# A change to a kernel

A Trainium2 kernel in Tile. Each change is traced through the code before it is run; then its result is given, and at the end why.

## The inputs

From the reference program:

~~~python
D_MODEL = 1024
BATCH = 1
SEQ = 256
DEPTH = 2
N_A_LAYERS = DEPTH // 2
N_B_LAYERS = DEPTH - N_A_LAYERS
N_DENSE_LAYERS = (DEPTH + 1) // 2
N_MOE_LAYERS = DEPTH // 2
SB_HEADS = 16
SB_HEAD_DIM = D_MODEL // SB_HEADS
DIFF_HEADS = 8
DIFF_HEAD_DIM = D_MODEL // (2 * DIFF_HEADS)
DIFF_V_DIM = 2 * DIFF_HEAD_DIM
LAMBDA_INIT_STD = 0.1
ROPE_THETA = 500000.0
ROPE_DIM = DIFF_HEAD_DIM // 4
D_FF_DENSE = 2816
N_EXPERTS = 8
TOP_K = 2
D_FF_EXPERT = 3584
BLOCK = 128
RMS_EPS = 1e-5
kernel_name = "yoco_stickbreaking_diffattn_moe_trunk"
_drawn_inputs = setup_inputs
def setup_inputs(seed: int = 0) -> dict:
    key = jax.random.key(seed)
    ks = jax.random.split(key, 24)
    f32 = jnp.float32
    D = D_MODEL
    def w(k, shape, fan_in):
        return jax.random.normal(k, shape, f32) * (fan_in ** -0.5)
    def gain(k, shape):
        return 1.0 + 0.02 * jax.random.normal(k, shape, f32)
    kv_width = 2 * DIFF_HEADS * DIFF_HEAD_DIM + DIFF_HEADS * DIFF_V_DIM
    return {
        "x": jax.random.normal(ks[0], (BATCH, SEQ, D), f32),
        "sb_norm_g": gain(ks[1], (N_A_LAYERS, D)),
        "sb_w_qkv": w(ks[2], (N_A_LAYERS, D, 3 * SB_HEADS * SB_HEAD_DIM), D),
        "sb_w_o": w(ks[3], (N_A_LAYERS, SB_HEADS * SB_HEAD_DIM, D), SB_HEADS * SB_HEAD_DIM),
        "kv_norm_g": gain(ks[4], (D,)),
        "diff_w_kv": w(ks[5], (D, kv_width), D),
        "diff_norm_g": gain(ks[6], (N_B_LAYERS, D)),
        "diff_w_q": w(ks[7], (N_B_LAYERS, D, 2 * DIFF_HEADS * DIFF_HEAD_DIM), D),
        "diff_lambda_q1": LAMBDA_INIT_STD * jax.random.normal(ks[8], (N_B_LAYERS, DIFF_HEAD_DIM), f32),
        "diff_lambda_k1": LAMBDA_INIT_STD * jax.random.normal(ks[9], (N_B_LAYERS, DIFF_HEAD_DIM), f32),
        "diff_lambda_q2": LAMBDA_INIT_STD * jax.random.normal(ks[10], (N_B_LAYERS, DIFF_HEAD_DIM), f32),
        "diff_lambda_k2": LAMBDA_INIT_STD * jax.random.normal(ks[11], (N_B_LAYERS, DIFF_HEAD_DIM), f32),
        "diff_subln_g": gain(ks[12], (N_B_LAYERS, DIFF_V_DIM)),
        "diff_w_o": w(ks[13], (N_B_LAYERS, DIFF_HEADS * DIFF_V_DIM, D), DIFF_HEADS * DIFF_V_DIM),
        "ffn_norm_g": gain(ks[14], (DEPTH, D)),
        "dense_w_gate_up": w(ks[15], (N_DENSE_LAYERS, D, 2 * D_FF_DENSE), D),
        "dense_w_down": w(ks[16], (N_DENSE_LAYERS, D_FF_DENSE, D), D_FF_DENSE),
        "moe_w_router": w(ks[17], (N_MOE_LAYERS, D, N_EXPERTS), D),
        "moe_w_gate_up": w(ks[18], (N_MOE_LAYERS, N_EXPERTS, D, 2 * D_FF_EXPERT), D),
        "moe_w_down": w(ks[19], (N_MOE_LAYERS, N_EXPERTS, D_FF_EXPERT, D), D_FF_EXPERT),
        "final_norm_g": gain(ks[20], (D,)),
    }
def setup_inputs(seed=0):
    import zlib
    import numpy as np
    out = dict(_drawn_inputs(seed))
    spreads = {}
    factors = {'diff_norm_g': 2.787,
     'diff_lambda_k1': 8.0,
     'diff_lambda_q2': 8.0,
     'final_norm_g': 8.721,
     'diff_subln_g': 3.769}
    for name, (base, spread) in spreads.items():
        noise = np.random.default_rng([zlib.crc32(name.encode()), seed]).standard_normal(out[name].shape)
        drawn = base * np.exp(spread * noise) if base else spread * noise
        out[name] = __import__('jax').numpy.asarray(drawn.astype(out[name].dtype))
    for name, factor in factors.items():
        out[name] = (out[name] * factor).astype(out[name].dtype)
    return out
~~~

## The kernel

This version passes the check below. Parts that the changes do not touch are left out, as marked.

~~~python
import math
from contextlib import ExitStack
import numpy as np
import concourse.bass as bass
import concourse.tile as tile
from concourse import mybir
from concourse._compat import with_exitstack
F32 = mybir.dt.float32
F32R = mybir.dt.float32r
I32 = mybir.dt.int32
AF = mybir.ActivationFunctionType
ALU = mybir.AluOpType
AX = mybir.AxisListType
PSUM = bass.MemoryType.PSUM
D = 1024
S = 256
FF = 2816
NE = 8
FE = 3584
EPS = 1e-5
LAMBDA_INIT = 0.8 - 0.6 * math.exp(-0.3)
BIG = 2.0 ** 100
RAW_BUFS = 9
SPLIT_BUFS = 4
_WIDTHS = [("ident", 128), ("mask_a", 128), ("mask_b", 128), ("neg_tri", 128), ("neg_one", 128), ("before", 128),
           ("one", 128), ("slots", 256), ("cos", 32), ("sin", 32), ("less", 64)]
_COLS, _at = {}, 0
for _n, _w in _WIDTHS:
    _COLS[_n] = (_at, _w)
    _at += _w
N_CONST = _at
N_EXACT = _COLS["slots"][0]
def make_consts():
    c = np.zeros((128, N_CONST), np.float32)
    def put(name, a):
        lo, w = _COLS[name]
        c[:, lo:lo + w] = np.broadcast_to(a, (128, w))
    i = np.arange(128)
    put("ident", np.eye(128))
    put("mask_a", np.where(i[:, None] < i[None, :], 0.0, -BIG))
    put("mask_b", np.where(i[None, :] <= i[:, None], 0.0, -BIG))
    put("neg_tri", np.where(i[:, None] >= i[None, :], -1.0, 0.0))
    put("neg_one", -1.0)
    put("one", 1.0)
    put("before", i[:, None] < i[None, :])
    put("slots", np.arange(256)[None, :])
    inv = np.float32(500000.0) ** (-np.arange(0, 16, 2, dtype=np.float32) / np.float32(16))
    ang = np.arange(S, dtype=np.float32)[:, None] * inv[None, :].astype(np.float32)
    cos, sin = np.cos(ang), np.sin(ang)
    put("cos", np.concatenate([cos, cos], 1).reshape(2, 128, 16).transpose(1, 0, 2).reshape(128, 32))
    put("sin", np.concatenate([-sin, sin], 1).reshape(2, 128, 16).transpose(1, 0, 2).reshape(128, 32))
    e = np.arange(NE)
    put("less", (e[None, :] < e[:, None]).reshape(1, 64))
    return c
class Clockwork:
    def __init__(self):
        self.now, self.n, self.due = 0, 0, []
    def later(self, steps, fn, *a):
        self.at(self.now + steps, fn, *a)
    def at(self, step, fn, *a):
        self.due.append((step, self.n, fn, a))
        self.n += 1
    def tick(self):
        self.now += 1
        ready = sorted(x[:2] + (k,) for k, x in enumerate(self.due) if x[0] <= self.now)
        for _, n, _ in ready:
            k = next(k for k, x in enumerate(self.due) if x[1] == n)
            _, _, fn, a = self.due.pop(k)
            fn(*a)
    def flush(self):
        while self.due:
            self.tick()
class Stream:
    def __init__(self, nc, raws, parts, items):
        self.nc, self.raws, self.parts, self.items = nc, raws, parts, items
        self.raw, self.split = {}, {}
        self.loaded = self.done = self.used = 0
    def start(self, n=RAW_BUFS):
        while self.loaded < min(n, len(self.items)):
            self._load()
    def _load(self):
        if self.loaded < len(self.items):
            ap = self.items[self.loaded][0]
            t = self.raws.tile([128, ap.shape[1], ap.shape[2]], F32, name="raw")
            self.nc.sync.dma_start(t, ap)
            self.raw[self.loaded] = t
            self.loaded += 1
    def _split(self):
# ... lines 89 to 97 left out
        hi = self.parts.tile([128, a, b], F32R, name="w_hi")
        lo = self.parts.tile([128, a, b], F32R, name="w_lo")
# ... lines 100 to 106 left out
    def next(self, ahead=SPLIT_BUFS - 1):
        while self.done < min(self.used + 1 + ahead, 2 * len(self.items)):
            self._split()
        self.used += 1
        return self.split.pop(self.used - 1)
@with_exitstack
def trunk(ctx: ExitStack, tc: tile.TileContext, a, cst, out, dbg=None):
# ... lines 114 to 116 left out
    consts = ctx.enter_context(tc.tile_pool(name="consts", bufs=1))
    raws = ctx.enter_context(tc.tile_pool(name="raws", bufs=RAW_BUFS))
    parts = ctx.enter_context(tc.tile_pool(name="parts", bufs=SPLIT_BUFS))
    work = Clockwork()
    def up(w, col, width=512):
        v = w[:, col:col + width].rearrange("(c p) f -> p c f", p=128)
        n = 2048 // width
        return [(v[:, k:k + n], False) for k in range(0, 8, n)]
    def down(w, row, rows, by_column):
        v = w[row:row + rows].rearrange("(c p) f -> p c f", p=128)
        if by_column and rows == 512:
            return [(v[:, :, n * 512:(n + 1) * 512], False) for n in range(2)]
        return [(v[:, k:k + 2], by_column) for k in range(0, rows // 128, 2)]
    wqkv, wo_a = a["sb_w_qkv"][0], a["sb_w_o"][0]
    wkv, wq, wo_b = a["diff_w_kv"], a["diff_w_q"][0], a["diff_w_o"][0]
# ... lines 132 to 134 left out
    def o_loads(w):
        v = w.rearrange("(c p) f -> p c f", p=128)
        return [(v[:, 2 * k:2 * k + 2], k == 3) for k in range(4)]
# ... lines 138 to 152 left out
    def moe_items():
        r = []
        order = [(e, f) for e in range(NE) for f in range(0, FE, 512)]
        for k in range(len(order) + 1):
            if k < len(order):
                e, f = order[k]
                r += up(egu[e], f) + up(egu[e], FE + f)
            if k:
                e, f = order[k - 1]
                r += down(ed[e], f, 512, False)
        return r
    items += moe_items()
    h = consts.tile([128, 2, D], F32)
    ident = consts.tile([128, 128], F32)
    C = consts.tile([128, N_CONST - N_EXACT], F32)
    R = consts.tile([128, N_EXACT], F32R)
    gcol = consts.tile([128, 64], F32)
    half_neg = consts.tile([128, 16], F32)
    lam = consts.tile([128, 4], F32)
    wr_r = consts.tile([128, 8, 2, NE], F32R)
    pos = consts.tile([128, 2, NE], F32)
    rg = consts.tile([128, 2, NE, 2], F32)
    most_i = consts.tile([128, 1], I32)
    rms = ctx.enter_context(tc.tile_pool(name="rms", bufs=2))
    xtp = ctx.enter_context(tc.tile_pool(name="xt", bufs=2))
    layer_a = ExitStack()
    qk = layer_a.enter_context(tc.tile_pool(name="qk_a", bufs=2))
    sc = layer_a.enter_context(tc.tile_pool(name="sc_a", bufs=2))
    early = sc.tile([128, 384], F32, name="e")
    grow, grow0 = early[:64, :128], early[:32, 128:256]
    wr = early[:, 256:320].rearrange("p (c e) -> p c e", e=NE)
    def const(name):
        lo, w = _COLS[name]
        return R[:, lo:lo + w] if lo < N_EXACT else C[:, lo - N_EXACT:lo - N_EXACT + w]
    def twice(name):
        return const(name).rearrange("p (a b) -> p a b", a=1).to_broadcast([128, 2, 128])
    nc.vector.memset(early[:64, :256], 0.0)
    nc.vector.memset(half_neg, -0.5)
    x_in = a["x"][0].rearrange("(t p) d -> p t d", p=128)
    W = Stream(nc, raws, parts, items)
# ... lines 193 to 204 left out
    W.start(3)
    nc.gpsimd.dma_start(R, cst[:, :N_EXACT])
    nc.sync.dma_start(C, cst[:, N_EXACT:])
    W.start()
    nc.scalar.preload_act_table_set("natural_log_exp_and_others")
    nc.gpsimd.dma_start(wr, a["moe_w_router"][0].rearrange("(c p) e -> p c e", p=128))
    def late_consts():
        p = zt()
        nc.tensor.transpose(p[:, :64], grow, ident[:64, :64])
        nc.vector.tensor_copy(gcol[:, 8:], p[:, 8:64])
        nc.scalar.copy(wr_r[:, :, 0], wr)
        nc.vector.tensor_tensor(wr_r[:, :, 1], wr, wr_r[:, :, 0].bitcast(F32), op=ALU.subtract)
    def rsqrt(dst, ss, n, width):
        m = rms.tile([128, 16], F32, name="ms")
        nc.vector.tensor_scalar(m[:, :n], ss, 1.0 / width, EPS, op0=ALU.mult, op1=ALU.add)
        nc.gpsimd.tensor_tensor(dst, m[:, :n], half_neg[:, :n], op=ALU.pow)
    def new_ss():
        return rms.tile([128, 2, 2], F32, name="ss")
    def squares(ss, n):
        for t in range(2):
            sq = rms.tile([128, 512], F32, name="sq", bufs=1)
            nc.scalar.activation(sq, h[:, t, n * 512:(n + 1) * 512], AF.Square, accum_out=ss[:, n, t:t + 1])
    def finish_scale(ss, r, rq=None):
        nc.vector.tensor_tensor(ss[:, 0], ss[:, 0], ss[:, 1], op=ALU.add)
        rsqrt(r, ss[:, 0], 2, D)
        if rq is not None:
            nc.vector.tensor_scalar(rq, r, 0.125, None, op0=ALU.mult)
    def new_r():
        return rms.tile([128, 2], F32, name="r"), rms.tile([128, 2], F32, name="rq")
    mm = ctx.enter_context(tc.tile_pool(name="mm", bufs=4, space=PSUM))
    zp = ctx.enter_context(tc.tile_pool(name="z", bufs=3, space=PSUM))
    op = ctx.enter_context(tc.tile_pool(name="o", bufs=1, space=PSUM))
    def zt():
        return zp.tile([128, 512], F32, name="z")
    def mt():
        return mm.tile([128, 512], F32, name="mm")
    def mm3(p, xh, xl, wh, wl, start, stop):
        nc.tensor.matmul(p, xh, wh, start=start, stop=False)
        nc.tensor.matmul(p, xh, wl, start=False, stop=False)
        nc.tensor.matmul(p, xl, wh, start=False, stop=stop)
    def split_t(ps, src, dsts, c0, scale):
# ... lines 246 to 250 left out
        for hi, lo, g in dsts:
            if g is None:
                nc.scalar.copy(hi[:, c0:c0 + 2], pv)
                nc.vector.tensor_tensor(lo[:, c0:c0 + 2], pv, hi[:, c0:c0 + 2].bitcast(F32), op=ALU.subtract)
                continue
            for c in range(2):
                col = gcol[:, g + scale * c:g + scale * c + 1]
                nc.scalar.activation(hi[:, c0 + c], pv[:, c], AF.Copy, scale=col)
                nc.vector.scalar_tensor_tensor(lo[:, c0 + c], pv[:, c], col, hi[:, c0 + c].bitcast(F32),
                                               op0=ALU.mult, op1=ALU.subtract)
    def to_t(nat, dst, t):
        p = mt().rearrange("p (c n) -> p c n", c=4)
        for c in range(4):
            nc.tensor.transpose(p[:, c], nat[:, t, c * 128:(c + 1) * 128], ident)
        if t:
            nc.vector.tensor_copy(dst[:, :, t * 128:(t + 1) * 128], p)
        else:
            nc.scalar.copy(dst[:, :, t * 128:(t + 1) * 128], p)
    def project(mm, xh, xl, width=512, nsub=4):
        ps = [mm.tile([128, 512], F32, name="mm") for _ in range(2)]
        a_n = 8 // nsub
        for s in range(nsub):
            wh, wl = W.next()
            for t in range(2):
                for k in range(a_n):
                    c = a_n * s + k
                    mm3(ps[t][:, :width], xh[:, c, t * 128:(t + 1) * 128], xl[:, c, t * 128:(t + 1) * 128],
                        wh[:, k], wl[:, k], c == 0, c == 7)
                work.tick()
        return ps
    def project_t(xh, xl, width=512, nsub=4):
        n_m, a_n = width // 128, 8 // nsub
        ps = [mt() for _ in range(n_m // 2)]
        for s in range(nsub):
            wh, wl = W.next()
            for m in range(n_m):
                p, cols = ps[m // 2][:, m % 2 * S:m % 2 * S + S], slice(m * 128, (m + 1) * 128)
                for k in range(a_n):
                    c = a_n * s + k
                    for n, (w, x) in enumerate(((wh, xh), (wh, xl), (wl, xh))):
                        nc.tensor.matmul(p, w[:, k, cols], x[:, c], start=c + m % 2 + n == 0, stop=c == 7 and n == 2,
                                         skip_group_check=True)
                if 2 * m % n_m == n_m - 2:
                    work.tick()
        return [p.rearrange("p (m n) -> p m n", m=2) for p in ps]
    def rows(r, dst):
        d = rms.tile([128, 512], F32, name="sq", bufs=1)
        for t in range(2):
            nc.vector.tensor_scalar(d[:, t * 128:(t + 1) * 128], ident, r[:, t:t + 1], None, op0=ALU.mult)
        def spread():
            p = zt()
            nc.tensor.matmul(p[:, :S], const("one").bitcast(F32), d[:, :S], start=True, stop=True)
            nc.scalar.copy(dst, p[:, :S])
        work.later(1, spread)
    def by_row(row):
        return row.rearrange("p (o n) -> p o n", o=1).to_broadcast([128, 2, S])
    def transpose_h(ps, dsts, half):
        for q in range(2):
            transpose_q(ps, dsts, 2 * half + q)
    def transpose_q(ps, dsts, q):
        c0 = 2 * q
        split_t(ps, lambda t, c: h[:, t, (c0 + c) * 128:(c0 + c + 1) * 128],
                [(hi, lo, g + c0) for hi, lo, g in dsts], c0, 1)
    def transpose_later(dsts, half):
        for q in range(2):
            work.later(2 + q, transpose_q, zt, dsts, 2 * half + q)
    def out_project(oh, ol, ready, between):
        ps = {(n, t): mt() for n in range(2) for t in range(2)}
        def products(n, t, c, wh, wl):
            mm3(ps[n, t], oh[:, c, t * 128:(t + 1) * 128], ol[:, c, t * 128:(t + 1) * 128], wh, wl, c == 0, c == 7)
# ... lines 321 to 337 left out
    def new_xt():
        return (xtp.tile([128, 8, S], F32R, name="x_hi"), xtp.tile([128, 8, S], F32R, name="x_lo"))
    with layer_a:
# ... lines 341 to 348 left out
        ss = new_ss()
# ... lines 350 to 352 left out
        rb = qk.tile([128, S], F32, name="rb", bufs=1)
# ... lines 354 to 356 left out
        def lambdas():
            v = rms.tile([128, 512], F32, name="sq", bufs=1)
            for k, n in enumerate(["q1", "k1", "q2", "k2"]):
                nc.gpsimd.dma_start(v[:, 64 * k:64 * k + 64], a[f"diff_lambda_{n}"].to_broadcast([128, 64]))
            def finish_lambdas():
                for k in range(2):
                    nc.vector.scalar_tensor_tensor(v[:, 256:320], v[:, 128 * k:128 * k + 64], 1.0,
                                                   v[:, 128 * k + 64:128 * k + 128], op0=ALU.mult, op1=ALU.mult,
                                                   accum_out=lam[:, k:k + 1])
                nc.scalar.activation(lam[:, :2], lam[:, :2], AF.Exp)
                nc.vector.tensor_tensor(lam[:, 2:3], lam[:, 1:2], lam[:, 0:1], op=ALU.subtract)
                nc.vector.tensor_scalar(lam[:, 3:4], lam[:, 2:3], -LAMBDA_INIT, None, op0=ALU.add)
            work.later(12, finish_lambdas)
        work.later(7, lambdas)
        def sb_heads(g, qT, kT, v, first, from_values):
            ws, zs, sps = {}, {}, {}
            ob = {}
            def scores(i):
# ... lines 375 to 380 left out
                nc.tensor.matmul(z[:, 128:256], k_[:, 128:], q_[:, 128:], start=False, stop=False,
                                 skip_group_check=True)
                nc.tensor.matmul(z[:, :256].rearrange("p (a b) -> p a b", a=2), const("ident"),
                                 twice("mask_a"), start=False, stop=False, skip_group_check=True)
                e = sc.tile([128, 384], F32, name="e")
                nc.scalar.activation(e, z[:, :384], AF.Abs)
                nc.scalar.activation(e, e, AF.Exp, scale=-1.0)
                nc.scalar.activation(e, e, AF.Ln, bias=1.0)
                nc.vector.scalar_tensor_tensor(e, z[:, :384], 0.0, e, op0=ALU.max, op1=ALU.add)
                hi, lo = sps[i] = [sc.tile([128, 384], F32R, name=f"sp_{n}") for n in ("hi", "lo")]
                nc.scalar.copy(hi, e)
                nc.vector.tensor_tensor(lo, e, hi.bitcast(F32), op=ALU.subtract)
            def weights(i):
                z, sp = zs.pop(i), sps.pop(i)
                for k in range(2):
                    nc.tensor.matmul(z[:, :384], const("neg_tri"), sp[k], start=False, stop=False, skip_group_check=True)
                    nc.tensor.matmul(z[:, 256:384], const("neg_one"), sp[k][:, 128:256], start=False, stop=bool(k),
                                     skip_group_check=True)
                w = ws[i] = qk.tile([128, 384], F32, name="w", bufs=9)
                nc.scalar.activation(w, z[:, :384], AF.Exp)
            def values(i):
                w = ws.pop(i)
                if i % 4 == 0:
                    ob[i // 4] = op.tile([128, 512], F32, name="o")
                r0 = 64 * (i % 2)
                o = ob[i // 4].rearrange("p (m n) -> p m n", m=2)[r0:r0 + 64, i // 2 % 2]
                c = slice(i * 64, (i + 1) * 64)
                w0 = w.rearrange("p (a n) -> p a n", n=128)[:, 0:3:2]
                nc.tensor.matmul(o.rearrange("p (a n) -> p a n", n=128), v[:, 0, c], w0, start=i % 4 < 2, stop=False,
                                 skip_group_check=True)
                nc.tensor.matmul(o[:, 128:], v[:, 1, c], w[:, 128:256], start=False, stop=True, skip_group_check=True)
            def finish(q):
                o = ob.pop(q).rearrange("p (m n) -> p m n", m=2)
                c = slice(4 * g + 2 * q, 4 * g + 2 * q + 2)
                nc.scalar.copy(oh[:, c], o)
                nc.vector.tensor_tensor(ol[:, c], o, oh[:, c].bitcast(F32), op=ALU.subtract)
                o_ready.add(2 * g + q)
            last = 0
            for i in range(8):
# ... lines 420 to 428 left out
        vs = [qk.tile([128, 2, 512], F32, name="v") for _ in range(2)]
        for g in range(2):
            qT = qk.tile([128, 4, S], F32, name="qT")
            kT = qk.tile([128, 4, S], F32, name="kT")
            for dst, scale in ((qT, 0.125), (kT, 1.0)):
                for m, p in enumerate(project_t(xh, xl)):
                    nc.vector.scalar_tensor_tensor(dst[:, 2 * m:2 * m + 2], p, scale, by_row(rb), op0=ALU.mult,
                                                   op1=ALU.mult)
            sb_heads(g, qT, kT, vs[g], base + 20 + 19 * g, base + 42 + 9 * g)
        for v in vs:
            ps = project(mm, xh, xl)
            nc.scalar.activation(v[:, 0], ps[0], AF.Copy, scale=r[:, 0:1])
            nc.vector.tensor_scalar(v[:, 1], ps[1], r[:, 1:2], None, op0=ALU.mult)
        x2 = new_xt()
        ss = new_ss()
        def after_a(n):
            transpose_later([x2 + (8,)], n)
            work.later(4, squares, ss, n)
        out_project(oh, ol, o_ready, after_a)
        xh, xl = x2
        nc.scalar.preload_act_table(AF.Silu)
    if "h1" in dbg:
        nc.sync.dma_start(dbg["h1"].rearrange("(t p) d -> p t d", p=128), h)
    with ExitStack() as st:
        fb = st.enter_context(tc.tile_pool(name="f_sb", bufs=2))
        r, _ = new_r()
        rb = fb.tile([128, S], F32, name="rb", bufs=1)
        work.later(6, finish_scale, ss, r)
        work.later(7, rows, r, rb)
        hts = {}
        def dense_down(k, after):
            ht, hl = hts.pop(k)
            n_c = f_chunks[k][1] // 128
            for n in range(2):
                ps = [mm.tile([128, 512], F32, name="mm") for _ in range(2)]
                for s in range(n_c // 2):
                    wh, wl = W.next()
                    for t in range(2):
                        for j in range(2):
                            c = 2 * s + j
                            mm3(ps[t], ht[:, c, t * 128:(t + 1) * 128], hl[:, c, t * 128:(t + 1) * 128],
                                wh[:, j], wl[:, j], c == 0, c == n_c - 1)
                        work.tick()
                for t in range(2):
                    hs = h[:, t, n * 512:(n + 1) * 512]
                    nc.vector.tensor_tensor(hs, ps[t], hs, op=ALU.add)
                after(n)
        n_f = len(f_chunks)
        xk, xq = new_xt(), []
        ss_b = new_ss()
        def after_f(n):
            transpose_later([tuple(xq) + (24,)], n)
            work.later(4, squares, ss_b, n)
        for k in range(n_f + 1):
            if k < n_f:
                n = f_chunks[k][1]
                nsub = 4 if n == 512 else 2
                sg = fb.tile([128, 4, S], F32, name="sg")
                ht = fb.tile([128, 4, S], F32R, name="ht_hi")
                hl = fb.tile([128, 4, S], F32R, name="ht_lo")
                hts[k] = (ht, hl)
                for m, p in enumerate(project_t(xh, xl, n, nsub)):
                    x = sg[:, 2 * m:2 * m + 2]
                    nc.vector.tensor_tensor(x, p, by_row(rb), op=ALU.mult)
                    nc.scalar.activation(x, x, AF.Silu)
                    nc.gpsimd.tensor_tensor(x, x, by_row(rb), op=ALU.mult)
                for m, p in enumerate(project_t(xh, xl, n, nsub)):
                    c = slice(2 * m, 2 * m + 2)
                    nc.vector.tensor_tensor(sg[:, c], p, sg[:, c], op=ALU.mult)
                    nc.scalar.copy(ht[:, c], sg[:, c])
                    nc.vector.tensor_tensor(hl[:, c], sg[:, c], ht[:, c].bitcast(F32), op=ALU.subtract)
# ... lines 500 to 502 left out
            if k:
                last = k == n_f
                dense_down(k - 1, after_f if last else lambda n: None)
    if "h2" in dbg:
        nc.sync.dma_start(dbg["h2"].rearrange("(t p) d -> p t d", p=128), h)
    attention = []
    with ExitStack() as st:
        qk = st.enter_context(tc.tile_pool(name="qk_b", bufs=2))
        sc = st.enter_context(tc.tile_pool(name="sc_b", bufs=2))
# ... lines 512 to 516 left out
        oT = []
        cos4 = const("cos").rearrange("p (t o n) -> p t o n", t=2, o=1)
        sin4 = const("sin").rearrange("p (t o n) -> p t o n", t=2, o=1)
        def to_rotary(ps, scale, dst):
            nat = qk.tile([128, 2, 512], F32, name="nat", bufs=1)
            nc.scalar.activation(nat[:, 0], ps[0], AF.Copy, scale=scale[:, 0:1])
            nc.vector.tensor_scalar(nat[:, 1], ps[1], scale[:, 1:2], None, op0=ALU.mult)
            x4 = nat.rearrange("p t (n d) -> p t n d", d=64)
            rot = sc.tile([128, 2, 8, 16], F32, name="rot", bufs=1)
            nc.vector.tensor_tensor(rot[:, :, :, :8], x4[:, :, :, 8:16],
                                    sin4[:, :, :, :8].to_broadcast([128, 2, 8, 8]), op=ALU.mult)
            nc.vector.tensor_tensor(rot[:, :, :, 8:], x4[:, :, :, :8],
                                    sin4[:, :, :, 8:].to_broadcast([128, 2, 8, 8]), op=ALU.mult)
            nc.vector.tensor_tensor(x4[:, :, :, :16], x4[:, :, :, :16],
                                    cos4.to_broadcast([128, 2, 8, 16]), op=ALU.mult)
            nc.vector.tensor_tensor(x4[:, :, :, :16], x4[:, :, :, :16], rot, op=ALU.add)
            for t in range(2):
                work.later(3 + t, to_t, nat, dst, t)
        tiles = (slice(0, 128), slice(128, 384))
        def diff_heads(g, qT, kT, v, first, from_values):
            es, zs, ws, ob, wts = {}, {}, {}, {}, {}
            def scores(i, j):
                if j == 0:
                    es[i] = ([sc.tile([128, 384], F32, name=f"e{k}", bufs=4 - 2 * k) for k in range(2)],
                             sc.tile([128, 4], F32, name="m"), sc.tile([128, 4], F32, name="s"))
# ... lines 542 to 545 left out
                nc.tensor.matmul(z[:, 128:384], q_[:, 128:], k_, start=False, stop=False, skip_group_check=True)
                nc.tensor.matmul(z.rearrange("p (a b) -> p a b", b=256)[:, :, :128], const("ident"),
                                 twice("mask_b"), start=False, stop=True,
                                 skip_group_check=True)
                zs[i, j] = z
            def maxima(i, j):
                for t in range(2):
                    nc.vector.tensor_reduce(es[i][1][:, 2 * j + t:2 * j + t + 1], zs[i, j][:, tiles[t]], axis=AX.X,
                                            op=ALU.max, negate=True)
            def exps(i, j):
                e, m, s = es[i]
                z = zs.pop((i, j))
                for t in range(2):
                    nc.scalar.activation(e[j][:, tiles[t]], z[:, tiles[t]], AF.Exp,
                                         bias=m[:, 2 * j + t:2 * j + t + 1], accum_out=s[:, 2 * j + t:2 * j + t + 1])
            def weights(i):
                e, _, s = es.pop(i)
                c = sc.tile([128, 4], F32, name="c")
                nc.vector.reciprocal(c, s)
                nc.vector.tensor_scalar(c[:, 2:], c[:, 2:], neg_lam, None, op0=ALU.mult)
                for t in range(2):
                    e0, e1 = e[0][:, tiles[t]], e[1][:, tiles[t]]
                    nc.vector.tensor_scalar(e1, e1, c[:, 2 + t:3 + t], None, op0=ALU.mult)
                    nc.vector.scalar_tensor_tensor(e0, e0, c[:, t:t + 1], e1, op0=ALU.mult, op1=ALU.add)
                ws[i] = e[0]
            def turn(i):
                w = ws.pop(i)
                z = tp_b()
                for c in range(3):
                    nc.tensor.transpose(z[:, c * 128:(c + 1) * 128], w[:, c * 128:(c + 1) * 128], ident)
                wt = wts[i] = qk.tile([128, 384], F32, name="wt", bufs=5)
                nc.scalar.copy(wt, z[:, :384])
            def values(i):
                w = wts.pop(i)
                if i % 2 == 0:
                    ob[i // 2] = op.tile([128, 512], F32, name="o")
                o = ob[i // 2].rearrange("p (t n) -> p t n", t=2)
                c, d = slice(i * 128, (i + 1) * 128), slice(i % 2 * 128, i % 2 * 128 + 128)
                nc.tensor.matmul(o[:, 0, d], w[:, :128], v[:, 0, c], start=i % 2 == 0, stop=True,
                                 skip_group_check=True)
                nc.tensor.matmul(o[:, 1, d], w[:, 128:256], v[:, 0, c], start=False, stop=False,
                                 skip_group_check=True)
                nc.tensor.matmul(o[:, 1, d], w[:, 256:384], v[:, 1, c], start=False, stop=True,
                                 skip_group_check=True)
            def finish(q):
                nat = qk.tile([128, 2, 256], F32, name="on")
                ro = sc.tile([128, 2, 2], F32, name="ro")
                o = ob.pop(q).rearrange("p (t n) -> p t n", t=2)
                for t in range(2):
                    sq = rms.tile([128, 512], F32, name="sq", bufs=1)
                    ss = sc.tile([128, 2], F32, name="oss")
                    nc.scalar.activation(sq[:, :256], o[:, t], AF.Square)
                    nc.vector.tensor_reduce(ss, sq[:, :256].rearrange("p (i d) -> p i d", d=128), axis=AX.X,
                                            op=ALU.add)
                    rsqrt(ro[:, t], ss, 2, 128)
                def scaled():
                    nc.vector.tensor_scalar(ro, ro, 1.0 - LAMBDA_INIT, None, op0=ALU.mult)
                    for t in range(2):
                        nc.vector.tensor_tensor(nat[:, t].rearrange("p (i d) -> p i d", d=128),
                                                o[:, t].rearrange("p (i d) -> p i d", d=128),
                                                ro[:, t, :, None].to_broadcast([128, 2, 128]), op=ALU.mult)
                def turn_o():
                    split_t(tp_b, lambda t, c: nat[:, t, c * 128:(c + 1) * 128], [(oT[0], oT[1], 32)], 4 * g + 2 * q, 0)
                    o_ready.add(2 * g + q)
                work.later(2, scaled)
                work.later(4, turn_o)
            last = 0
# ... lines 613 to 625 left out
        def tp_b():
            return mt() if work.now < base + 46 else zt()
        base = work.now
        vs = [qk.tile([128, 2, 512], F32, name="v") for _ in range(2)]
        for g in range(2):
            qT = qk.tile([128, 4, S], F32, name="qT")
            kT = qk.tile([128, 4, S], F32, name="kT")
# ... lines 633 to 637 left out
        for v in vs:
            ps = project(mm, *xk)
            nc.scalar.activation(v[:, 0], ps[0], AF.Copy, scale=r[:, 0:1])
            nc.vector.tensor_scalar(v[:, 1], ps[1], r[:, 1:2], None, op0=ALU.mult)
        attention.extend([st.pop_all()])
    xT = new_xt()
    ss = new_ss()
    hg, pls = [], []
    eb = None
    route = {}
    def after_b(n):
        nonlocal eb
        if n == 0:
            attention.pop().close()
            eb = ctx.enter_context(tc.tile_pool(name="expert", bufs=2))
            route["gn"] = eb.tile([128, 2, 512], F32, name="g", bufs=1)
            nc.gpsimd.dma_start(route["gn"].rearrange("p n d -> p (n d)"),
                                a["ffn_norm_g"][1:2].to_broadcast([128, D]))
        for q in range(2):
            work.later(2 - n + q, transpose_q, zt, [xT + (40,)], 2 * n + q)
        if n == 0:
            work.later(4, squares, ss, n)
    out_project(*oT, o_ready, after_b)
    nc.scalar.preload_act_table(AF.Silu)
# ... lines 662 to 665 left out
    def logits(n):
        if not pls:
            pls.append(op.tile([128, 512], F32, name="o"))
        p = pls[0]
        for t in range(2):
            for c in range(4 * n, 4 * n + 4):
                cols = slice(t * 128, (t + 1) * 128)
                nc.tensor.matmul(p[:, 16 * t:16 * t + 16], xT[0][:, c, cols],
                                 wr_r[:, c].rearrange("p k e -> p (k e)"), start=c == 0 and t == 0,
                                 stop=False, skip_group_check=True)
                nc.tensor.matmul(p[:, 16 * t:16 * t + 8], xT[1][:, c, cols], wr_r[:, c, 0], start=False,
                                 stop=c == 7, skip_group_check=True)
    def split_half(n):
        cols = slice(n * 512, (n + 1) * 512)
        for t in range(2):
            x = route.pop(t)
            nc.scalar.copy(hg_hi[:, t, cols], x)
            nc.vector.tensor_tensor(hg_lo[:, t, cols], x, hg_hi[:, t, cols].bitcast(F32), op=ALU.subtract)
    def times_gain(n):
        for t in range(2):
            route[t] = eb.tile([128, 512], F32, name="sge")
            nc.gpsimd.tensor_tensor(route[t], h[:, t, n * 512:(n + 1) * 512], route["gn"][:, n], op=ALU.mult)
    def small(name, shape, dtype=F32):
        route[name] = eb.tile(shape, dtype, name=name, bufs=1)
        return route[name]
    def choice():
        lg = small("lg", [128, 2, NE])
        pv = pls[0][:, :32].rearrange("p (t k e) -> p t k e", t=2, k=2)
        nc.vector.tensor_copy(lg, pv[:, :, 0])
        nc.vector.tensor_tensor(lg, pv[:, :, 1], lg, op=ALU.add)
        li = lg[:, :, :, None].to_broadcast([128, 2, NE, NE])
        lj = lg[:, :, None, :].to_broadcast([128, 2, NE, NE])
        gtr = small("gtr", [128, 2, NE, NE])
        eqr = small("eqr", [128, 2, NE, NE])
        less = const("less").rearrange("p (o i j) -> p o i j", o=1, i=NE).to_broadcast([128, 2, NE, NE])
        nc.vector.tensor_tensor(eqr, lj, li, op=ALU.is_equal)
        nc.vector.tensor_tensor(eqr, eqr, less, op=ALU.mult)
        nc.vector.tensor_tensor(gtr, lj, li, op=ALU.is_gt)
        nc.vector.tensor_tensor(gtr, gtr, eqr, op=ALU.add)
        rank = small("rank", [128, 2, NE])
        nc.vector.tensor_reduce(rank, gtr, axis=AX.X, op=ALU.add)
        nc.vector.tensor_scalar(small("sel", [128, 2, NE], F32R), rank, 2.0, None, op0=ALU.is_lt)
    def positions():
        sel = route["sel"]
        pc = zt()
        for t in range(2):
            o = pc[:, 8 * t:8 * t + 8]
            nc.tensor.matmul(o, const("before"), sel[:, t], start=t == 0, stop=not t, skip_group_check=True)
        nc.tensor.matmul(pc[:, 8:16], const("one"), sel[:, 0], start=False, stop=True, skip_group_check=True)
        for t in range(2):
            nc.tensor.matmul(pc[:, 16:24], const("one"), sel[:, t], start=False, stop=bool(t), skip_group_check=True)
        pos2 = pos.rearrange("p t e -> p (t e)")
        nc.vector.scalar_tensor_tensor(pos2, pc[:, :16], 1.0, sel.bitcast(F32).rearrange("p t e -> p (t e)"),
                                       op0=ALU.add, op1=ALU.mult)
        nc.vector.tensor_scalar(pos2, pos2, -1.0, None, op0=ALU.add)
        most = small("most", [128, 1])
        nc.vector.tensor_reduce(most, pc[:, 16:24], axis=AX.X, op=ALU.max)
        nc.vector.tensor_copy(most_i, most)
    def gates():
        lg, sel = route["lg"], route["sel"].bitcast(F32)
        for t in range(2):
            nc.vector.tensor_scalar(lg[:, t], lg[:, t], r[:, t:t + 1], None, op0=ALU.mult)
        top, tot = small("top", [128, 2]), small("tot", [128, 2])
        nc.vector.tensor_reduce(top, lg, axis=AX.X, op=ALU.max, negate=True)
        for t in range(2):
            nc.scalar.activation(lg[:, t], lg[:, t], AF.Exp, bias=top[:, t:t + 1])
        nc.scalar.preload_act_table(AF.Silu)
        nc.vector.tensor_tensor(lg, lg, sel, op=ALU.mult)
        nc.vector.tensor_reduce(tot, lg, axis=AX.X, op=ALU.add)
        nc.vector.reciprocal(tot, tot)
        for t in range(2):
            nc.vector.tensor_copy(rg[:, t, :, 0], r[:, t:t + 1].to_broadcast([128, NE]))
            nc.vector.tensor_scalar(rg[:, t, :, 1], lg[:, t], tot[:, t:t + 1], None, op0=ALU.mult)
    def gt():
        return zt()
    def tt():
        return mm.tile([128, 512], F32, name="mm")
    def experts(slot0, W):
        chunks = [(e, f) for e in range(NE) for f in range(0, FE, 512)]
        per = FE // 512
        xs, acc, hts = {}, {}, {}
        def choose(e):
            x = xs[e] = {}
            x["s"] = eb.tile([128, 2, 128], F32R, name="pick")
            x["st"] = eb.tile([128, 2, 128], F32R, name="pick_t")
            x["hi"], x["lo"] = (eb.tile([128, 8, 128], F32R, name=f"xe_{k}") for k in ("hi", "lo"))
            x["rg"] = eb.tile([128, 2], F32, name="rge")
            slots = const("slots")[:, slot0:slot0 + 128]
            for t in range(2):
                nc.vector.tensor_scalar(x["s"][:, t], slots, pos[:, t, e:e + 1], None, op0=ALU.is_equal)
        def pick(p, e, hi, lo, col):
            n = 0
            for c in range(4):
                cols = slice(col + c * 128, col + (c + 1) * 128)
                for src in (hi, lo):
                    for t in range(2):
                        nc.tensor.matmul(p[:, c], src[:, t, cols], xs[e]["s"][:, t], start=n == 0, stop=n % 4 == 3,
                                         skip_group_check=True)
                        n += 1
        def gather(e, q):
            x = xs[e]
            p = gt().rearrange("p (c n) -> p c n", c=4)
            pick(p, e, hg_hi, hg_lo, 512 * q)
            hi, lo = x["hi"][:, 4 * q:4 * q + 4], x["lo"][:, 4 * q:4 * q + 4]
            nc.scalar.copy(hi, p)
            nc.vector.tensor_tensor(lo, p, hi.bitcast(F32), op=ALU.subtract)
        def slot_scales(e):
            x = xs[e]
            p = gt()
            s = x["s"].bitcast(F32)
            for t in range(2):
                nc.tensor.matmul(p[:, :2], s[:, t], rg[:, t, e], start=t == 0, stop=bool(t), skip_group_check=True)
            for t in range(2):
                nc.tensor.transpose(p[:, 128 * (t + 1):128 * (t + 2)], s[:, t], ident)
            nc.vector.tensor_copy(x["rg"], p[:, :2])
            nc.scalar.copy(x["st"], p[:, 128:384].rearrange("p (t n) -> p t n", t=2))
        def half_project(x):
            p = mm.tile([128, 512], F32, name="mm")
            for s in range(4):
                wh, wl = W.next()
                for k in range(2):
                    c = 2 * s + k
                    mm3(p, x["hi"][:, c], x["lo"][:, c], wh[:, k], wl[:, k], c == 0, c == 7)
                work.tick()
            return p
        def turn(k, hh):
            p = tt().rearrange("p (c n) -> p c n", c=4)
            for c in range(4):
                nc.tensor.transpose(p[:, c], hh[:, c * 128:(c + 1) * 128], ident)
            hi = eb.tile([128, 4, 128], F32R, name="he_hi")
            lo = eb.tile([128, 4, 128], F32R, name="he_lo")
            hts[k] = (hi, lo)
            nc.scalar.copy(hi, p)
            nc.vector.tensor_tensor(lo, p, hi.bitcast(F32), op=ALU.subtract)
        def expert_down(k):
            e, f = chunks[k]
            if f == 0:
                acc[e] = [op.tile([128, 512], F32, name="o"), zt()]
            hi, lo = hts.pop(k)
            for j in range(4):
                wh, wl = W.next()
                for n in range(2):
                    cols = slice(n * 512, (n + 1) * 512)
                    mm3(acc[e][n], hi[:, j], lo[:, j], wh[:, 0, cols], wl[:, 0, cols], f == 0 and j == 0,
                        f == FE - 512 and j == 3)
                work.tick()
        def give_back(e):
            x, ps = xs.pop(e), acc.pop(e)
            yh = eb.tile([128, D], F32R, name="ye_hi", bufs=1)
            yl = eb.tile([128, D], F32R, name="ye_lo", bufs=1)
            gate = x["rg"][:, 1:2]
            for n in range(2):
                cols = slice(n * 512, (n + 1) * 512)
                nc.scalar.activation(yh[:, cols], ps[n], AF.Copy, scale=gate)
                nc.vector.scalar_tensor_tensor(yl[:, cols], ps[n], gate, yh[:, cols].bitcast(F32), op0=ALU.mult,
                                               op1=ALU.subtract)
            def put(n, t):
                cols = slice(n * 512, (n + 1) * 512)
                p = gt()
                nc.tensor.matmul(p, x["st"][:, t], yh[:, cols], start=True, stop=False)
                nc.tensor.matmul(p, x["st"][:, t], yl[:, cols], start=False, stop=True)
                nc.vector.tensor_tensor(h[:, t, cols], p, h[:, t, cols], op=ALU.add)
            for n in range(2):
                for t in range(2):
                    work.later(2 + 2 * n + t, put, n, t)
        def prepare(e, at):
            work.later(at, choose, e)
            work.later(at + 1, gather, e, 0)
            work.later(at + 3, gather, e, 1)
            work.later(at + 5, slot_scales, e)
        def whole():
            times_gain(0)
            work.later(3, logits, 0)
            work.later(5, logits, 1)
            work.later(5, choice)
            work.later(5, squares, ss, 1)
            work.later(5, split_half, 0)
            work.later(5, times_gain, 1)
            work.later(6, positions)
            work.later(6, choose, 0)
            work.later(6, finish_scale, ss, r)
            work.later(7, gather, 0, 0)
            work.later(7, split_half, 1)
            work.later(9, gather, 0, 1)
            work.later(9, gates)
            work.later(11, slot_scales, 0)
            pg = project(mm, *xT)
            sg = eb.tile([128, 2, 512], F32, name="g", bufs=1)
            hi, lo = (eb.tile([128, 8, 128], F32R, name=f"xe_{k}").rearrange("p c n -> p (c n)")
                      .rearrange("p (t f) -> p t f", t=2) for k in ("hi", "lo"))
            for t in range(2):
                nc.scalar.activation(sg[:, t], pg[t], AF.Silu, scale=r[:, t:t + 1])
                nc.scalar.copy(hi[:, t], sg[:, t])
                nc.vector.tensor_tensor(lo[:, t], sg[:, t], hi[:, t].bitcast(F32), op=ALU.subtract)
            chosen = eb.tile([128, 512], F32, name="sge")
            def choose_gate():
                p = zt()
                for k, src in enumerate((hi, lo)):
                    for t in range(2):
                        nc.tensor.matmul(p, xs[0]["s"][:, t], src[:, t], start=k + t == 0, stop=k + t == 2)
                nc.scalar.copy(chosen, p)
            work.later(3, choose_gate)
            return chosen
        if slot0:
            choose(0)
            gather(0, 0)
            gather(0, 1)
            slot_scales(0)
        for k in range(len(chunks) + 1):
            if k < len(chunks):
                e, f = chunks[k]
                if f == 512 * (per - 2) and e + 1 < NE:
                    prepare(e + 1, 1)
                if k == 0 and not slot0:
                    sg, x = whole(), xs[0]
                else:
                    x = xs[e]
                    pg = half_project(x)
                    sg = eb.tile([128, 512], F32, name="sge")
                    nc.scalar.activation(sg, pg, AF.Silu, scale=x["rg"][:, 0:1])
                pu = half_project(x)
                nc.vector.scalar_tensor_tensor(sg, pu, x["rg"][:, 0:1], sg, op0=ALU.mult, op1=ALU.mult)
                work.later(3, turn, k, sg)
            else:
                work.tick()
            if k:
                expert_down(k - 1)
                if chunks[k - 1][1] == FE - 512:
                    give_back(chunks[k - 1][0])
        work.flush()
    experts(0, W)
    gf = eb.tile([128, D], F32, name="g", bufs=1)
    nc.gpsimd.dma_start(gf, a["final_norm_g"].rearrange("(o d) -> o d", o=1).to_broadcast([128, D]))
    if "h4" in dbg:
        nc.sync.dma_start(dbg["h4"].rearrange("(t p) d -> p t d", p=128), h)
    n_most = nc.values_load(most_i[0:1, 0:1], min_val=0, max_val=S)
    with tc.If(n_most > 128):
        again = Stream(nc, raws, parts, moe_items())
        again.start()
        experts(128, again)
    r, _ = new_r()
    ss = new_ss()
    for n in range(2):
        squares(ss, n)
    finish_scale(ss, r)
    for t in range(2):
        nc.vector.scalar_tensor_tensor(h[:, t], h[:, t], r[:, t:t + 1], gf, op0=ALU.mult, op1=ALU.mult)
        nc.sync.dma_start(out[0, t * 128:(t + 1) * 128], h[:, t])
_INS = ["x", "sb_norm_g", "sb_w_qkv", "sb_w_o", "kv_norm_g", "diff_w_kv", "diff_norm_g", "diff_w_q",
        "diff_lambda_q1", "diff_lambda_k1", "diff_lambda_q2", "diff_lambda_k2", "diff_subln_g", "diff_w_o",
        "ffn_norm_g", "dense_w_gate_up", "dense_w_down", "moe_w_router", "moe_w_gate_up", "moe_w_down",
        "final_norm_g"]
def kernel(**inputs):
    import concourse.bacc as bacc
    from concourse.bass_utils import run_bass_kernel_spmd
    nc = bacc.Bacc("TRN2", target_bir_lowering=False, num_devices=1)
    arrays = {f"in_{n}": np.ascontiguousarray(inputs[n]) for n in _INS}
    arrays["in_consts"] = make_consts()
    aps = {k: nc.dram_tensor(k, v.shape, mybir.dt.from_np(v.dtype), kind="ExternalInput").ap()
           for k, v in arrays.items()}
    out = nc.dram_tensor("out", (1, S, D), F32, kind="ExternalOutput").ap()
# ... lines 927 to 931 left out
~~~

## The check

Each version is built for the chip and then run in the instruction-level simulator with its race detector on. The run must end, and the outputs must be finite and agree with the reference within bounds. A version can fail by a data race, a semaphore race, a deadlock, NaN or inf, wrong values, a read of memory that it has not written, or a refusal by the build. The simulator fills memory that was never written with NaN and refuses most reads of bytes that still belong to an earlier tile. Tile gives a tile its slot at its first write; tiles of one tag take their slots in the order in which the code first writes them, while other ready work may be reordered; a deadlock over slots is found when the kernel is built.

## Change 1, to the kernel above

~~~diff
--- before.py
+++ after.py
@@ -454,7 +454,7 @@
         r, _ = new_r()
         rb = fb.tile([128, S], F32, name="rb", bufs=1)
         work.later(6, finish_scale, ss, r)
-        work.later(7, rows, r, rb)
+        work.later(8, rows, r, rb)
         hts = {}
         def dense_down(k, after):
             ht, hl = hts.pop(k)
~~~

### Trace

1. One hunk. `work.later(7, rows, r, rb)` becomes `work.later(8, rows, r, rb)` in the dense block. It moves, in the order of tracing, two VectorE writes into a tile of tag `sq` (pool `rms`, `bufs=1`), a read of `r`, and, one tick after, `spread`: a PSUM tile of tag `z` (`bufs=3`), one matmul and the ScalarE write of `rb` (pool `f_sb`, `[128, 256]` fp32). No shape, engine, operand or pool size changes.

2. The clock. Call `work.now` at this line T. `later` queues at `self.now + steps`; `tick` does `self.now += 1` and runs everything with `x[0] <= self.now`. So `finish_scale` runs at T+6, `rows` now at T+8. `rows` ends with `work.later(1, spread)` while `now` is T+8, so `spread` is due at T+9. The `ready` list is formed before the calls, so `spread` cannot run in that same tick. Before the change: `rows` at T+7, `spread` at T+8.

3. Who writes `rb`? In `rows` itself the only writes are to `d`: `nc.vector.tensor_scalar(d[:, t * 128:(t + 1) * 128], ident, r[:, t:t + 1], ...)`. The single write of `dst` is `nc.scalar.copy(dst, p[:, :S])` in `spread`. This `rb` is a fresh tile, `fb.tile([128, S], F32, name="rb", bufs=1)`, not the `rb` of pool `qk_a`, and no printed line writes it earlier.

4. Ticks between T and the first read. From the changed line to the loop there are only definitions, `new_xt()` and `new_ss()`; none ticks. For k = 0, `n = f_chunks[0][1]`; the definition of `f_chunks` is left out. The code takes `nsub = 4 if n == 512 else 2`, and FF = 2816 = 5·512 + 256, so both widths are counted.

5. Width 512: `n_m` = 4, `nsub` = 4. The tick condition is `2 * m % n_m == n_m - 2`, that is `(2m) % 4 == 2`. m = 0 gives 0, m = 1 gives 2, m = 2 gives 0, m = 3 gives 2. Two ticks per s: s = 0 reaches T+1, T+2; s = 1 T+3, T+4; s = 2 T+5, T+6 (`finish_scale`); s = 3 T+7, T+8 (`rows`). `project_t` returns with `now` = T+8. This agrees with the old constant: 7 + 1 = 8 put `spread` on the very last tick, with no slack.

6. Width 256: `n_m` = 2, `nsub` = 2, condition `(2m) % 2 == 0`, true for both m: four ticks, return at T+4. Neither constant would have `rb` written by then, so a passing original does not start with this width; were it so, the read would precede the write even further. The count of step 5 is the one to follow.

7. Does anything trace `spread` before the read? `project_t` returns a list, so all eight ticks are over when the loop body starts. Its first line, m = 0, is `nc.vector.tensor_tensor(x, p, by_row(rb), op=ALU.mult)`, followed by Silu and `nc.gpsimd.tensor_tensor(x, x, by_row(rb), op=ALU.mult)`; m = 1 repeats both. No `work.tick()` stands in this body. The next tick, T+9, comes at s = 0, m = 1 of the second `project_t`. Four reads of `rb`, all 128 partitions and 256 columns, are therefore traced before its first write.

8. Can Tile reorder the write ahead? Tile takes its dependencies from trace order: a read traced before a write does not depend on that write; the later `nc.scalar.copy` would instead be ordered after the readers. A tile gets its slot at its first write, so the VectorE read names a tile without data of its own. The bytes of `f_sb` are either unwritten or left from pools closed with `layer_a`. The fault follows from the Python order alone and is the same on every schedule.

9. `r` in `rows`: written by `rsqrt` inside `finish_scale` at T+6, read at T+8, still write before read. Closed by `work.later(6, finish_scale, ss, r)`.

10. Tag `sq`, one slot: `d` is written at T+8 and last read by the matmul at T+9. The `squares` calls queued by `after_a` with delay 4 fall at or before T+4, and those of `after_f` come only at k = n_f. No other `sq` tile is opened between T+8 and T+9.

11. Tag `z`: `spread` takes one tile at T+9, written with `start=True, stop=True` and freed by the copy. The transposes from `after_a` are due by T+3, so the three slots are not crowded and no cycle over slots forms.

12. Later trips, k ≥ 1 up to the last chunk, read `rb` after T+9 and are sound taken alone.

13. Weighing. The only fault is the four reads of `rb` at k = 0, one tick before `spread` is traced; it is certain. NaN or wrong values in `sg`, `ht` and `h` would be its consequences and rank behind it. Whether the read is flagged while building or while simulating is not settled by the printed lines, and the Trainium skill does not say. The forecast is a failure on a read of memory not yet written under that tile, at `nc.vector.tensor_tensor(x, p, by_row(rb), op=ALU.mult)`.

Verdict before the run: it reads memory that it has not written, or goes out of bounds (chance of passing: 2 in 100).

### Result

The version read memory that it had not written, or went out of bounds.

~~~text
RuntimeError: Attempt to read data for sbuf tensor rb_1368 (id: 202) accessed memory that's potentially conflicting with
  - rb_158 (line 353, id: 31)
~~~

## Trying a fix

Step 7 found this: the first product with `by_row(rb)` is traced before `spread`. `rb_1368` (id 202) is the dense block's tile; `rb_158` (line 353, id 31) is layer A's, whose old bytes step 8 anticipated. The repair must trace `spread` within tick T+8.

~~~diff
--- before.py
+++ after.py
@@ -294,5 +294,5 @@
                     work.tick()
         return [p.rearrange("p (m n) -> p m n", m=2) for p in ps]
-    def rows(r, dst):
+    def rows(r, dst, wait=1):
         d = rms.tile([128, 512], F32, name="sq", bufs=1)
         for t in range(2):
@@ -302,5 +302,8 @@
             nc.tensor.matmul(p[:, :S], const("one").bitcast(F32), d[:, :S], start=True, stop=True)
             nc.scalar.copy(dst, p[:, :S])
-        work.later(1, spread)
+        if wait:
+            work.later(wait, spread)
+        else:
+            spread()
     def by_row(row):
         return row.rearrange("p (o n) -> p o n", o=1).to_broadcast([128, 2, S])
@@ -455,5 +458,5 @@
         rb = fb.tile([128, S], F32, name="rb", bufs=1)
         work.later(6, finish_scale, ss, r)
-        work.later(8, rows, r, rb)
+        work.later(8, rows, r, rb, 0)
         hts = {}
         def dense_down(k, after):
~~~

`rows` stays at T+8 and calls `spread` directly, so the write of `rb` is traced on the last tick of the first `project_t`, before all four reads. The default of 1 leaves other callers alone. The matmul now follows the two writes of `d` at once, an ordinary dependency that Tile orders. `spread` takes its `z` tile at T+8, as in the passing kernel, so no new slot pressure arises. Little risk remains. Chance of passing: 95 in 100.

The patched version passed the check.

The run confirms that tracing `spread` at T+8 closes the fault; the patched version was not run on a chip. The patch cures it and keeps `rows` at T+8, giving up the one-tick gap between the writes of `d` and the matmul. The first try's "must trace `spread` within tick T+8" is too narrow: a `work.tick()` before the four reads would also place the write first.

## Why change 1 failed

Trace order decides: `Clockwork` sets it, and a read traced before a tile's first write finds no data of that tile, here bytes that still belong to an earlier one. The rule comes from the code and the check. Before the change, `work.later(7, rows, r, rb)` put `spread` on the eighth tick, ahead of the reads.

A chip would be harmed (not run): the copy is ordered behind the readers, so chunk 0 takes whatever those bytes hold, and if they hold layer A's row scales, these were formed before the attention update, since `qT` and `kT` use them ahead of `out_project`; the lines that fill them are left out.

The trace in hindsight. The clock count of steps 2, 5 and 7 decided it, and it holds. Steps 4 and 6 rested on the left-out `f_chunks` and inferred a first width of 512 from the passing original; step 10's placing of `squares` and step 11's of the transposes rested on left-out lines of `out_project`. The message settles step 8's open choice: the bytes were left from a pool closed with `layer_a`, not unwritten. Step 13's doubt closes on a refused read of conflicting memory, which is the simulator's check. The patched version passed with `spread` moved back to T+8, which bears out the count.

To carry over. When a delay in a tick-driven trace queue is raised, add any nested `later` behind it and count the ticks up to the first traced read of the tile that the deferred call writes; the write must be traced before that read.
